# A change to a kernel

A Trainium2 kernel in raw Bass. Each change is traced through the code before it is run; then its result is given, and at the end why.

## The inputs

From the reference program:

~~~python
D_MODEL = 1024
BATCH = 1
SEQ = 512
DEPTH = 2
GRID_W = 64
N_HEADS = 16
N_KV_HEADS = 4
HEAD_DIM = D_MODEL // N_HEADS
GROUP = N_HEADS // N_KV_HEADS
Q_BLOCK = 128
ROPE_THETA = 10000.0
ATTN_QKV = N_HEADS * HEAD_DIM + 2 * N_KV_HEADS * HEAD_DIM
GLA_HEADS = 4
GLA_DK = D_MODEL // 2 // GLA_HEADS
GLA_DV = D_MODEL // GLA_HEADS
GLA_QK = GLA_HEADS * GLA_DK
GLA_V = GLA_HEADS * GLA_DV
GATE_RANK = 16
GATE_TAU = 16.0
GLA_CHUNK = 64
GLA_IN = 2 * GLA_QK + 2 * GLA_V + 2 * GATE_RANK
D_FF = 4 * D_MODEL
N_MIXERS = 2
N_ATTN = (DEPTH + 1) // 2
N_GLA = DEPTH // 2
EPS = 1e-6
DEPTH_2 = 1
CHUNK = 64
HEAD_DIM_2 = 64
A_HEADS = 4
A_LEFT_CHUNKS = 8
A_MAX_REL = 128
B_HEADS = 4
C_HEADS = 4
IDX_HEADS = 4
IDX_DIM = 64
TOPK_MAX = 256
N_BRANCH = 3
MIX_W = 256
D_FF_2 = 2816
CONV_W = 3
NEG = -1e30
N_IN = sum(COL_SIZES)
_drawn_inputs = setup_inputs
def setup_inputs(seed=0):
    out = dict(first_inputs(seed))
    for name, value in second_inputs(seed + 1).items():
        if name != "x":
            out[name + "_2"] = value
    return out
def setup_inputs(seed=0):
    import zlib
    import numpy as np
    out = dict(_drawn_inputs(seed))
    spreads = {}
    factors = {'attn_q_norm': 5.477,
     'attn_k_norm': 5.869,
     'b_ada_2': 2.711,
     'b_gate_2': 27.701,
     'rel_table_2': 4.588,
     'conv_b_2': 8.0,
     'gla_b_gate': 2.755}
    for name, (base, spread) in spreads.items():
        noise = np.random.default_rng([zlib.crc32(name.encode()), seed]).standard_normal(out[name].shape)
        drawn = base * np.exp(spread * noise) if base else spread * noise
        out[name] = __import__('jax').numpy.asarray(drawn.astype(out[name].dtype))
    for name, factor in factors.items():
        out[name] = (out[name] * factor).astype(out[name].dtype)
    return out
~~~

## The kernel

This version passes the check below. Parts that the changes do not touch are left out, as marked.

~~~python
from contextlib import ExitStack
import numpy as np
import concourse.bass as bass
import concourse.mybir as mybir
F32 = mybir.dt.float32
F32R = mybir.dt.float32r
ALU = mybir.AluOpType
ACT = mybir.ActivationFunctionType
AX = mybir.AxisListType.X
P = 128
S = 512
D = 1024
KT = D // P
TT = S // P
# ... lines 15 to 50 left out
    _at += _n
N_PRM = _at
IDENT, HALVES, ROT_A, ROT_B, CAUSAL, ADMIT = (P * i for i in range(6))
RESET = 6 * P
N_CON = RESET + S
def build(nc, xT_d, wb_d, ada_d, prm_d, con_d, rope_d, gup_d, rel_d, sel_d, out_d):
    with ExitStack() as ctx:
        def sb(name, shape, dt=F32, scope=ctx):
            return scope.enter_context(nc.sbuf_tensor(name, shape, dt))
        def sem(name):
# ... lines 61 to 67 stand in the diff
        w_hi = sb("w_hi", [P, 2, 2048], F32R)
        w_lo = sb("w_lo", [P, 2, 2048], F32R)
        with ExitStack() as scope:
            sb("con_pad0", [P, HALVES], F32, scope)
            con_r = sb("con_r", [P, 2 * P], F32R, scope)
            sb("con_pad1", [P, 3 * P], F32, scope)
            sel_r = sb("sel_r", [P, 4 * P], F32R, scope)
        con = sb("con", [P, N_CON])
        prm = sb("prm", [P, N_PRM])
        ones = sb("ones", [P, P])
        modT = sb("modT", [P, 48])
        gain2 = sb("gain2", [P, 4, KT])
        sq = sb("sq", [P, 2, 1024])
        with ExitStack() as scope:
            cum2 = sb("cum2", [P, S], F32R, scope)
        rstd = sb("rstd", [P, S])
        identr = sb("identr", [P, P], F32R)
        ps = ctx.enter_context(nc.psum_tensor("ps", [P, 8, S], F32))
        trow = sq[:].rearrange("p a (b s) -> p (a b) s", s=S)
        def pc(name, i=0, n=1):
            return prm[:, PRM[name] + i:PRM[name] + i + n]
        cact = pc("c", 0, KT)
        def mat(at):
            return con[:, at:at + P]
        def scoped(specs):
            with ExitStack() as scope:
                return {n: sb(n, s, d, scope) for n, s, d in specs}
# ... lines 95 to 108 stand in the diff
            ("m_xhi", [P, KT, S], F32R), ("m_xlo", [P, KT, S], F32R)])
        with ExitStack() as scope:
            gl = {n: sb(n, s, F32, scope) for n, s in [
                ("g_q", [P, 2, GLA_H, S]), ("g_k", [P, 2, GLA_H, S]), ("g_v", [P, TT, D]), ("g_r", [P, KT, S]),
                ("g_a", [P, 2, TT, P]), ("g_dec", [P, 2, GLA_H, NCH]), ("g_tot", [P, GLA_H, NCH]), ("g_dec2", [P, 2, GLA_H, TT])]}
            with ExitStack() as s2:
                gl.update({n: sb(n, s, F32, s2) for n, s in [
                    ("g_x", [P, GLA_H, S]), ("g_t", [P, GLA_H, S]), ("g_z", [32, S]), ("g_up", [32, 2, S])]})
            with ExitStack() as s2:
                gl.update({n: sb(n, s, F32, s2) for n, s in [
                    ("g_s", [P, 2, TT, GLA_DV]), ("g_kd", [P, 2, S]), ("g_kt", [P, 2, TT, P])]})
        with ExitStack() as scope:
            mx = {n: sb(n, s, d, scope) for n, s, d in [("x_yhi", [P, 6, S], F32R)]}
            with ExitStack() as s2:
                mx.update({n: sb(n, s, F32, s2) for n, s in [("x_pad", [P, 2, S]), ("x_braw", [P, 4, 256])]})
            mx["x_ylo"] = sb("x_ylo", [P, 6, S], F32R, scope)
# ... lines 125 to 127 left out
            mx["x_gate0"] = sb("x_gate0", [P, 3, 1024], F32, scope)
            with ExitStack() as s2:
                mx.update({n: sb(n, s, F32R, s2) for n, s in [("c_q2", [P, 4, S]), ("c_kh", [P, 1, S]), ("c_kl", [P, 1, S])]})
            mx["x_gate1"] = sb("x_gate1", [P, 3, 1024], F32, scope)
            with ExitStack() as s2:
                mx["x_mask"] = sb("x_mask", [P, 9 * P], F32, s2)
            mx["x_mask_r"] = sb("x_mask_r", [P, 9 * P], F32R, scope)
# ... lines 135 to 142 left out
            with ExitStack() as s2:
                mx.update({n: sb(n, s, d, s2) for n, s, d in [
                    ("x_mhi", [P, KT, S], F32R), ("x_mlo", [P, KT, S], F32R), ("x_m", [P, 2, 1024], F32)]})
        ff = scoped([
            ("y", [P, KT, S], F32), ("f_hi", [P, 2, 2, S], F32R), ("f_lo", [P, 2, 2, S], F32R),
            ("f_c", [P, 2, 1024], F32), ("f_r", [P, 2, 1024], F32), ("f_prm", [P, 2, 8], F32)])
        y = ff["y"]
        x_in = [sem(f"x_in{c}") for c in range(4)]
        prm_in, con_in, rope_in, rope2_in, gup_in = map(sem, ("prm_in", "con_in", "rope_in", "rope2_in", "gup_in"))
        ones_set, ident_set = sem("ones_set"), sem("ident_set")
        w_in = [sem("w_in0"), sem("w_in1")]
        hi_done, split_done = sem("hi_done"), sem("split_done")
        block_done = sem("block_done")
        n_sq, n_ssq, n_std, n_fold = sem("n_sq"), sem("n_ssq"), sem("n_std"), sem("n_folded")
        n_row, n_hi, n_app, n_gained = sem("n_row"), sem("n_hi"), sem("n_app"), sem("n_gained")
        chain = sem("dve_chain")
        achain = sem("act_chain")
        out_st = sem("out_st")
# ... lines 161 to 169 left out
        def split_hi(act, b, slot):
# ... lines 171 to 173 left out
            act.activation(w_hi[:, slot], w_raw[:, slot], ACT.Copy).then_inc(hi_done, 1)
        def _land(b, slot):
            return 16 * (b // 2 + 1) if isinstance(b, int) else (b - slot) * 8 + 16
        def split_lo(dve, b, slot):
            dve.wait_ge(hi_done, b + 1)
            dve.tensor_tensor(w_lo[:, slot], w_raw[:, slot], w_hi[:, slot].bitcast(F32), ALU.subtract).then_inc(split_done, 1)
        def quarter_hi(act, b, slot, i):
# ... lines 181 to 183 left out
            w = slice(512 * i, 512 * i + 512)
            ins = act.activation(w_hi[:, slot, w], w_raw[:, slot, w], ACT.Copy)
            if i == 3:
                ins.then_inc(hi_done, 1)
        def quarter_lo(dve, b, slot, i):
            if i == 0:
                dve.wait_ge(hi_done, b + 1)
            w = slice(512 * i, 512 * i + 512)
            ins = dve.tensor_tensor(w_lo[:, slot, w], w_raw[:, slot, w], w_hi[:, slot, w].bitcast(F32), ALU.subtract)
# ... lines 193 to 200 left out
        def three(pe, out, w, h, start, stop):
            pe.matmul(out, w[0], h[0], start=start, stop=False)
            pe.matmul(out, w[0], h[1], start=False, stop=False)
            return pe.matmul(out, w[1], h[0], start=False, stop=stop)
        def wtile(slot, at):
            return w_hi[:, slot, at:at + P], w_lo[:, slot, at:at + P]
        def pe_block(pe, b, slot, hh, pair, rows=None, ntiles=2, each=None, tiles=range(KT)):
            pe.wait_ge(split_done, b + 1)
            for k in tiles:
# ... lines 210 to 213 left out
                for n in range(ntiles):
                    last = three(pe, ps[:, 2 * pair + n, :], wtile(slot, k * 256 + n * P),
                                 (hh[0][:, k, :], hh[1][:, k, :]), k == 0, k == KT - 1)
            return last.then_inc(block_done, 1) if KT - 1 in tiles else last
        def pe_token_block(pe, b, slot, pair, width=256, count=True, after=None):
            pe.wait_ge(split_done, b + 1)
            for t in range(TT):
                out = ps[:, 2 * pair + t // 2, (t % 2) * 256:(t % 2) * 256 + width]
                for k in range(KT):
                    rows = slice(t * P, (t + 1) * P)
                    w = slice(k * 256, k * 256 + width)
                    pe.matmul(out, h_hi[:, k, rows], w_hi[:, slot, w], start=k == 0, stop=False)
                    pe.matmul(out, h_lo[:, k, rows], w_hi[:, slot, w], start=False, stop=False)
                    last = pe.matmul(out, h_hi[:, k, rows], w_lo[:, slot, w], start=False, stop=k == KT - 1)
# ... lines 228 to 230 left out
        two = lambda ap: ap.rearrange("p (a s) -> p a s", a=2)
# ... lines 232 to 234 left out
        def squares(n):
            return {5: mx["x_sq"], 7: ff["f_c"]}.get(n, sq)
# ... lines 237 to 244 left out
        n_half = sem("n_half")
        def third_square(n):
            return (ff["f_r"][:, 1] if n == 8 else ml["m_r"][:, 0]).rearrange("p (a s) -> p a s", a=2)
        def act_square(act, n, j, src):
# ... lines 249 to 268 left out
            if n == 4:
                for i in range(2):
                    ins = act.activation(to[:, i, :], src[:, 2 * j + i, :], ACT.Square, scale=G_ROOT[:, 2 * j + i:2 * j + i + 1])
            else:
                ins = act.activation(to, src[:, 2 * j:2 * j + 2, :], ACT.Square)
# ... lines 274 to 295 left out
        def dve_fold(dve, n):
            dve.wait_ge(n_sq, 4 * n + 3)
            dve.wait_ge(n_fold, 2 * FOLDED.index(n) + 1)
            dve.tensor_tensor(two(sq[:, 0]), two(sq[:, 0]), third_square(n), ALU.add).then_inc(n_fold, 1)
# ... lines 300 to 306 left out
        def act_norm_h(act, n, m, bank, shift=None):
            act_std(act, n, bank)
            for k in range(KT):
                act.wait_ge(n_row, 8 * m + k + 1)
                if shift is None:
                    act.activation(h_hi[:, k, :], trow[:, k % 4], ACT.Copy).then_inc(n_hi, 1)
                else:
                    act.activation(h_hi[:, k, :], trow[:, k % 4], ACT.Identity, bias=shift[:, k:k + 1]).then_inc(n_hi, 1)
        def dve_norm_h(dve, n, m, gain, shift=None):
            dve_rstd(dve, n)
            for k in range(KT + 1):
                if k < KT:
                    if k >= 4:
                        dve.wait_ge(n_app, 8 * n + k - 3)
                    dve.scalar_tensor_tensor(out=trow[:, k % 4], in0=x[:, k, :], scalar=gain[:, k:k + 1], in1=rstd[:],
                                             op0=ALU.mult, op1=ALU.mult).then_inc(n_row, 1)
                if k >= 1:
# ... lines 324 to 327 left out
                    if shift is None:
                        dve.tensor_tensor(h_lo[:, i, :], trow[:, i % 4], hi, ALU.subtract).then_inc(n_app, 1)
                    else:
                        dve.scalar_tensor_tensor(out=h_lo[:, i, :], in0=trow[:, i % 4], scalar=shift[:, i:i + 1], in1=hi,
                                                 op0=ALU.add, op1=ALU.subtract).then_inc(n_app, 1)
        def dve_norm_x(dve, n, gain, k):
            if k == 0:
                dve_rstd(dve, n)
            dve.scalar_tensor_tensor(out=x[:, k, :], in0=x[:, k, :], scalar=gain[:, k:k + 1], in1=X_R4[:],
                                     op0=ALU.mult, op1=ALU.mult).then_inc(n_app, 1)
        def both_gains_dve(dve):
            gf = pc("final", 0, KT)
            dve.memset(EPS2, EPS * EPS)
            dve.tensor_tensor(G_ROOT, gf, gf, ALU.mult)
            dve.tensor_tensor(G_BOTH, gf, gain2[:, 0, :], ALU.mult).then_inc(g_both, 1)
# ... lines 343 to 347 left out
        g_both = sem("g_both")
        def dve_norm_add(dve, n, gain):
            dve_rstd(dve, n)
            for k in range(KT + 1):
                if k < KT:
                    if k >= 4:
                        dve.wait_ge(n_app, 8 * n + k - 3)
                    dve.scalar_tensor_tensor(out=trow[:, k % 4], in0=y[:, k, :], scalar=gain[:, k:k + 1], in1=rstd[:],
                                             op0=ALU.mult, op1=ALU.mult).then_inc(y_row, 1)
# ... lines 357 to 360 left out
        y_row = sem("y_row")
        ynorms = {6: 0, 8: 1}
        proj_ev = sem("proj_ev")
        def mlp_hi(act, i, j):
            for k in (2 * j, 2 * j + 1):
                act.activation(ml["m_xhi"][:, k, :], x[:, k, :], ACT.Copy, scale=pc("norm_mlp", 8 * i + k)).then_inc(n_gained, 1)
        def mlp_lo(dve, i, j):
            for k in (2 * j, 2 * j + 1):
                dve.wait_ge(n_gained, 8 * i + k + 1)
                dve.scalar_tensor_tensor(out=ml["m_xlo"][:, k, :], in0=x[:, k, :], scalar=pc("norm_mlp", 8 * i + k),
                                         in1=ml["m_xhi"][:, k, :].bitcast(F32), op0=ALU.mult, op1=ALU.subtract).then_inc(n_app, 1)
        def proj_pair(i, j):
            return 3 if j == 0 else j % 2
        def pe_proj(pe, i, b0, hh, n, bank, each, tiles=range(KT)):
            for j in range(4):
# ... lines 376 to 378 left out
                pe_block(pe, b, b % 2, hh, proj_pair(i, j), each=each if j == 0 else None, tiles=tiles if j == 0 else range(KT))
# ... lines 380 to 394 left out
        def dve_proj(dve, i, b0, dst, add):
            for j in range(4):
                b = b0 + j
                dve.wait_ge(block_done, b + 1)
                d = dst[:, 2 * j:2 * j + 2, :]
                if add:
                    dve.tensor_tensor(d, d, pair_(proj_pair(i, j)), ALU.add).then_inc(proj_ev, 1)
                    dve.wait_ge(proj_ev, 4 * i + j + 1)
                    mlp_lo(dve, i, j)
                else:
                    dve.tensor_copy(d, pair_(proj_pair(i, j))).then_inc(proj_ev, 1)
# ... lines 406 to 423 stand in the diff
            return at_[name][:].rearrange("p (g r) s -> p g r s", r=2)[:, :, r, :]
        def v_heads(name, r):
            return at_[name][:].rearrange("p t (g r) n -> p t g r n", r=2)[:, :, :, r, 64 * r:64 * r + 64]
        def v_tokens(r):
            return ps[:, 2:4, :].rearrange("p a (b g r d) -> p (a b) g r d", b=2, g=2, r=2)[:, :, :, r, :]
        def attn_pe(pe):
            def aux(a):
                if a == 0:
                    pe.wait_ge(con_in, 16)
                pe.wait_ge(a_raw, a + 1)
# ... lines 434 to 440 stand in the diff
                if j >= 2:
                    pe.wait_ge(a_raw, j - 1)
                if j == V_BLOCK:
                    pe_token_block(pe, b, b % 2, (j + 1) % 2, after=lambda t: aux(j - 1) if t == 0 else None)
                elif j == 0 or j > V_BLOCK:
                    pe_block(pe, b, b % 2, HH, (j + 1) % 2, rows=0 if j == 0 else None)
                else:
                    pe_block(pe, b, b % 2, HH, (j + 1) % 2, tiles=range(2))
                    aux(j - 1)
                    pe_block(pe, b, b % 2, HH, (j + 1) % 2, tiles=range(2, KT))
            def scores(u):
                h, qt = divmod(u, TT)
                if u == 0:
                    pe.wait_ge(a_rs, LAST)
                    pe.wait_ge(a_dup, 64)
                    pe.wait_ge(a_ready, 2)
                if u == 4 * TT:
                    pe.wait_ge(a_ready, LAST)
                if u == 12 * TT:
                    pe.wait_ge(a_ready, LAST + 1)
                if u >= 4:
                    pe.wait_ge(a_exp, u - 3)
                kv = 2 * (h // 8) + h % 2
                q = at_["a_q2"][:, h, qt * P:(qt + 1) * P]
                pe.matmul(ps[:, 4 + u % 4, :], q, at_["a_kh"][:, kv, :], start=True, stop=False)
                pe.matmul(ps[:, 4 + u % 4, :], q, at_["a_kl"][:, kv, :], start=False, stop=True).then_inc(a_S, 1)
# ... lines 467 to 473 stand in the diff
                for c in range(TT):
                    w = slice(c * P, (c + 1) * P)
                    last = pe.transpose(ps[:, 2 + u % 2, w], trow[:, u % 4, w], identr[:].bitcast(F32))
                last.then_inc(a_T, 1)
            def values(u):
# ... lines 479 to 491 stand in the diff
                if s < NU:
                    scores(s)
                if s == 2:
                    aux(LAST)
                if s == NU + 3:
                    pe.wait_ge(a_exp, NU)
                    project(range(2))
                if s >= A_LAG:
                    values(s - A_LAG)
                if 0 <= s - 3 < NU:
                    turn(s - 3)
            project(range(2, KT - 1))
        def attn_act(act):
            def evacuate(a):
                j = BLOCK_OF[a]
                act.wait_ge(block_done, B_QKV + j + 1)
                if a >= 1:
# ... lines 509 to 515 stand in the diff
                if a >= 1:
                    act.wait_ge(a_rows, a)
                at = 0 if a == LAST else 4
                alink(act, act.activation(two(at_["a_rs"][:]), ps[:, at:at + 2, :], ACT.Ln, bias=pc("eps"), scale=1.0 / HD))
                act.activation(at_["a_rs"][:], at_["a_rs"][:], ACT.Exp, scale=-0.5).then_inc(a_rs, 1)
            def q_hi(a):
# ... lines 522 to 533 stand in the diff
                if j >= 1:
                    q_hi(j - 1)
                root(j)
            take_v()
            next_hi(act, B_QKV + V_BLOCK + 2, (B_QKV + V_BLOCK) % 2)
            q_hi(LAST - 1)
            def probs(u):
                act.wait_ge(a_top, u // 2 + 1)
# ... lines 542 to 547 stand in the diff
                    act.wait_ge(a_on, h - 1)
                inv = at_["a_inv"][own[h % 2]]
                act.activation(inv, ps[own[1 - h % 2], h % 2, :], ACT.Ln).then_inc(a_ln, 1)
                act.wait_ge(a_ln, h + 1)
                act.activation(inv, inv, ACT.Exp, scale=-1.0).then_inc(a_inv_s, 1)
# ... lines 553 to 571 stand in the diff
            def cosine(a):
                dve.wait_ge(a_raw, a + 1)
                if a == 0:
# ... lines 575 to 590 stand in the diff
            def low(a, r):
# ... lines 592 to 598 stand in the diff
                    at = slice(2 * a - 2, 2 * a)
                    ins = dve.tensor_tensor(a_q2[own[1 - r], at, r, :], rot, a_q2[own[r], at, r, :].bitcast(F32), ALU.subtract)
                if r == 1:
# ... lines 602 to 607 stand in the diff
                if j < V_BLOCK:
                    cosine(j)
                    sine(j)
                    rotated(j)
                    rooted(j)
            def top(u):
# ... lines 614 to 638 stand in the diff
                    sine(LAST)
                if s == 10:
                    rotated(LAST)
                if s == 12:
                    rooted(LAST)
                if s in (16, 18):
                    low(LAST, s // 2 - 8)
# ... lines 646 to 652 stand in the diff
                    pool.wait_ge(a_rows, a - 1)
                for i in range(4):
                    to, of = slice(32 * i, 32 * i + 32), slice(32 * (i ^ 1), 32 * (i ^ 1) + 32)
                    pool.dma_start(at_["a_sw"][to, a % 2], at_["a_g"][of, a % 2]).then_inc(a_swap[a % 2], 16)
            swap(0)
            swap(1)
            pool.wait_ge(a_ready, 1)
            for name in ("a_kh", "a_kl"):
                for r in range(2):
                    kv = kv_heads(name, r)
# ... lines 663 to 671 stand in the diff
            if not (isinstance(u, int) and u < 2):
                pe.wait_ge(m_relu, c - 1)
            pe_block(pe, b, slot, (ml["m_xhi"], ml["m_xlo"]), par, rows=rows, each=each)
        def mlp_out(pe, i, u, par, b, slot, after=None):
            c = MLP_UNITS * i + u
            pe.wait_ge(m_lo, c + 1)
            pe.wait_ge(split_done, b + 1)
            for q in range(4):
                if not (isinstance(u, int) and u == 0 and q < 2):
                    pe.wait_ge(m_add, 4 * c + q - 1)
                for k in range(2):
                    for n in range(2):
                        last = three(pe, ps[:, 4 + 2 * (q % 2) + n, :], wtile(slot, k * 1024 + (2 * q + n) * P),
# ... lines 685 to 711 left out
        def mlp_act_in(act, i, u, par, b, slot, more=True):
# ... lines 713 to 716 left out
            r = two(ml["m_r"][:, par])
            act.activation(ml["m_hi"][:, par], r, ACT.Square)
            act.activation(r, r, ACT.Square).then_inc(m_hi, 1)
# ... lines 720 to 747 left out
        def mlp_dve_in(dve, i, u, par, b, slot, prev=True):
# ... lines 749 to 755 left out
            dve.scalar_tensor_tensor(out=two(r), in0=pair_(par), scalar=0.0, in1=rstd[:].unsqueeze(1).to_broadcast([P, 2, S]),
                                     op0=ALU.max, op1=ALU.mult).then_inc(m_relu, 1)
# ... lines 758 to 763 left out
            dve.tensor_tensor(ml["m_lo"][:, par], r.rearrange("p (a s) -> p a s", a=2), ml["m_hi"][:, par].bitcast(F32),
                              ALU.subtract).then_inc(m_lo, 1)
# ... lines 766 to 784 left out
        g_ev, g_ev2, g_log, g_xr, g_x2, g_b, g_e1, g_e2, g_qk = map(sem, (
            "g_ev", "g_ev2", "g_logits", "g_x_ready", "g_soft", "g_cum", "g_exp", "g_expn", "g_qk"))
        g_aT, g_ac, g_qi, g_am, g_kd, g_kT, g_kc, g_ckv, g_st, g_O, g_sq, g_ss, g_rt, g_oh, g_ol, g_row = map(sem, (
            "g_aT", "g_a_copied", "g_q_inter", "g_a_masked", "g_kd_s", "g_kT", "g_kt_s", "g_ckv", "g_states", "g_O", "g_sq",
            "g_ss", "g_root", "g_o_hi", "g_o_lo", "g_row"))
        g_or = sem("g_o_rooted")
# ... lines 791 to 876 left out
        def gla_act(act, b0):
# ... lines 878 to 895 left out
            def turned(h):
                for d in range(2):
# ... lines 898 to 900 left out
                    act.activation(gl["g_kt"][:, d], ps[:, half_of(h) + 2 * d + 1, :].rearrange("p (t k) -> p t k", t=TT), ACT.Copy).then_inc(g_kc, 1)
            for j in range(N_GLA):
                b = b0 + j
                act.wait_ge(block_done, b + 1)
                if j == 0:
                    act.activation(gl["g_z"][:], ps[0:32, 0, :], ACT.Copy).then_inc(g_ev, 1)
                elif j < 5:
                    t, i = ("g_q", 2 * (j - 1)) if j < 3 else ("g_k", 2 * (j - 3))
                    act.activation(gl[t][:, 0, i:i + 2, :], pair_(j % 2), ACT.Copy, scale=GLA_DK ** -0.5 if j < 3 else 1.0).then_inc(g_ev, 1)
                elif j < 9:
                    c = 256 * (j - 5)
                    act.activation(gl["g_v"][:, :, c:c + 256], pair_(j % 2).rearrange("p a (b n) -> p (a b) n", n=256), ACT.Copy).then_inc(g_ev, 1)
# ... lines 913 to 927 left out
            for h in range(GLA_H):
# ... lines 929 to 933 left out
                act.activation(two(sq[:, 0]), ps[:, half_of(h):half_of(h) + 2, :], ACT.Square).then_inc(g_sq, 1)
# ... lines 935 to 941 left out
                for i in range(2):
                    act.wait_ge(g_row, 2 * h + i + 1)
                    act.activation(h_hi[:, 2 * h + i, :], gl["g_r"][:, 2 * h + i, :], ACT.Copy).then_inc(g_oh, 1)
        def gla_dve(dve, b0):
            def cumulate(d):
# ... lines 947 to 959 left out
                dve.tensor_tensor(first, first, half_totals(0), ALU.subtract if d == 0 else ALU.add).then_inc(g_b, 1)
            def scaled(d):
# ... lines 962 to 965 left out
                dve.tensor_tensor(qk("g_k", d), gl["g_k"][:, 0], gl["g_t"][:], ALU.mult).then_inc(g_qk, 1)
            def decayed(h):
                for d in range(2):
                    if h >= 1:
                        dve.wait_ge(g_kT, 2 * h)
                    dve.tensor_tensor(by_tile(gl["g_kd"][:, d]), by_tile(qk("g_k", d)[:, h, :]), half_decay(d, h, 1 - d), ALU.mult).then_inc(g_kd, 1)
            def queries(h):
                for d in range(2):
                    dve.wait_ge(g_aT, 2 * h + d + 1)
                    q = by_tile(qk("g_q", d)[:, h, :])
                    dve.tensor_tensor(q, q, half_decay(d, h, d), ALU.mult).then_inc(g_qi, 1)
# ... lines 977 to 1025 left out
            def gated(h):
                dve.wait_ge(g_or, h + 1)
                for i in range(2):
                    r = gl["g_r"][:, 2 * h + i, :]
                    dve.tensor_tensor(r, r, sq[:, 1, i * S:(i + 1) * S], ALU.mult).then_inc(g_row, 1)
                for i in range(2):
# ... lines 1032 to 1034 left out
                    dve.tensor_tensor(h_lo[:, f, :], gl["g_r"][:, f, :], h_hi[:, f, :].bitcast(F32), ALU.subtract).then_inc(g_ol, 1)
# ... lines 1036 to 1056 left out
        ada_in, ada_row, ada_used, ada_sum, mod_set = [sem("ada_in0"), sem("ada_in1")], sem("ada_row"), sem("ada_used"), sem("ada_sum"), sem("mod_set")
        c_set, ada_acc_s = sem("c_set"), sem("ada_acc_s")
        def ada_pool(pool, half):
# ... lines 1060 to 1065 left out
            for j in range(j0, j0 + HALF_ADA):
                pool.wait_ge(ada_in[j % 2], 16 * (j // 2 + 1))
                for k in range(KT):
# ... lines 1069 to 1072 left out
                    pool.tensor_scalar(ml["ada_t"][:, k % 2], w, cact[:, k:k + 1], None, ALU.mult).then_inc(ada_row, 1)
# ... lines 1074 to 1083 left out
        def ada_pe(pe, half):
            pe.wait_ge(ada_acc_s, KT * HALF_ADA * (half + 1))
# ... lines 1086 to 1088 left out
        def ada_dve(dve, half):
            dve.wait_ge(ada_sum, half + 1)
# ... lines 1091 to 1096 left out
            dve.wait_ge(mod_set, half + 1)
        x_raw, x_aux, x_rot, x_tok, x_wi = map(sem, ("x_raw", "x_aux", "x_rot_s", "x_tokens", "x_weights"))
        i_S, i_relu, i_acc, f_raw, f_soft, f_row, bias_in, sel_in = map(sem, (
            "i_scores", "i_relu", "i_acc", "f_raw", "f_soft", "f_row", "bias_in", "sel_in"))
        x_consts, x_bset, x_bhi, x_bias, x_cosd = map(sem, ("x_constants", "x_bias_set", "x_bias_hi", "x_bias_lo", "x_cos_done"))
        c_hi, c_lo, m_set = map(sem, ("c_hi", "c_lo", "mask_set"))
        x_khi, x_klo, x_qhi, x_qlo, x_v, x_ones, x_dup = map(sem, (
            "x_k_hi", "x_k_lo", "x_q_hi", "x_q_lo", "x_values", "x_ones", "x_dup"))
        X_S, X_top, X_exp, X_T, X_pt, X_PV, X_ln, X_inv, X_on, X_oh, X_ol = map(sem, (
            "x_scores", "x_max", "x_exp", "x_turned", "x_p_turned", "x_pv", "x_ln", "x_inv", "x_o_norm", "x_o_hi", "x_o_lo"))
        t_raw, t_sig, t_use, t_sum, t_hi, t_lo, t_br = map(sem, (
            "t_raw", "t_gate", "t_used", "t_merged", "t_hi", "t_lo", "t_branch"))
        SCORES = [(qt, h) for qt in range(1, TT) for h in range(4)]
# ... lines 1110 to 1140 left out
        def mix_pe(pe, b0):
# ... lines 1142 to 1161 left out
            def index_score(i):
                qt, h = SCORES[i]
# ... lines 1164 to 1203 left out
            def scores(u):
                f, hh, qt = u // 16, u // TT % 4, u % TT
# ... lines 1206 to 1244 left out
            def values(u):
                g, qt = u // TT, u % TT
# ... lines 1247 to 1293 left out
        def mix_act(act, b0):
            def tokens(pair, n0, n1):
                return pair_(pair).rearrange("p a (b n) -> p (a b) n", n=256)[:, :, n0:n1]
            def raw(a, j, pair):
# ... lines 1298 to 1300 left out
                act.activation(two(mx["x_g"][:]), pair_(pair), ACT.Copy).then_inc(x_raw, 1)
            def keys(i, pair, r):
                act.activation(by_parity("b_k2", r)[own[r]], pair_(pair)[own[r]], ACT.Copy).then_inc(x_khi, 1)
            def queries(i, pair, r):
                act.activation(by_parity("b_q2", r)[own[r]], pair_(pair)[own[r]], ACT.Copy, scale=HD ** -0.5).then_inc(x_qhi, 1)
            def values_of(pair):
                act.wait_ge(x_ones, 2)
                src = tokens(pair, 0, 256).rearrange("p t (g r d) -> p t g r d", g=2, r=2)
                dst = mx["b_v"][:].rearrange("p t (g r) n -> p t g r n", r=2)
                for r in range(2):
                    act.activation(dst[:, :, :, r, 64 * r:64 * r + 64], src[:, :, :, r, :], ACT.Copy).then_inc(x_v, 1)
# ... lines 1312 to 1315 left out
            act.activation(mx["c_kh"][:], two(mx["x_rot"][:])[:, 0:1, :], ACT.Copy).then_inc(c_hi, 1)
            act.wait_ge(block_done, b0 + 3)
            act.activation(F_LOG, ps[0:4, 6, :], ACT.Identity, bias=pc("b_forget")[0:4]).then_inc(f_raw, 1)
            act.activation(C_WI, tokens(0, 132, 136), ACT.Copy, scale=0.5).then_inc(x_wi, 1)
# ... lines 1320 to 1338 left out
            act.activation(BIAS_HI, BIAS_RAW, ACT.Copy).then_inc(x_bhi, 1)
# ... lines 1340 to 1348 left out
            for r in range(2):
                act.activation(by_parity("c_q2", r)[own[r]], two(mx["x_rot"][own[r]]), ACT.Copy, scale=HD ** -0.5).then_inc(c_hi, 1)
# ... lines 1351 to 1359 left out
            def turned(u):
# ... lines 1361 to 1364 left out
                act.activation(x_pt[:, u % 2, 0:n], ps[:, 3, 0:n], ACT.Copy).then_inc(X_pt, 1)
            def inverse(g):
                pair, r = g // 2, g % 2
                act.wait_ge(X_PV, TT * (g + 1))
                if pair >= 2:
                    act.wait_ge(X_ol, pair - 1)
                inv = mx["x_o"][own[r], pair % 2, :]
                act.activation(inv, ps[own[1 - r], 6 + r, :], ACT.Ln).then_inc(X_ln, 1)
                act.wait_ge(X_ln, g + 1)
                act.activation(inv, inv, ACT.Exp, scale=-1.0).then_inc(X_inv, 1)
            def out_hi(pair):
                act.wait_ge(X_on, 2 * pair + 2)
                act.activation(mx["x_yhi"][:, y_tile(pair), :], mx["x_o"][:, pair % 2, :], ACT.Copy).then_inc(X_oh, 1)
# ... lines 1378 to 1417 left out
        def mix_dve(dve, b0):
            def rope(a):
# ... lines 1420 to 1432 left out
                rot, g = two(mx["x_rot"][:]), two(mx["x_g"][:])
                if a == 0:
                    dve.tensor_tensor(rot[:, 0, :], rot[:, 0, :], g[:, 0, :], ALU.add)
                    dve.tensor_tensor(mx["x_ki"][:, 0, :], rot[:, 1, :], g[:, 1, :], ALU.add).then_inc(x_rot, 1)
# ... lines 1437 to 1439 left out
                elif a == 1:
                    dve.tensor_tensor(mx["x_qi"][:], rot, g, ALU.add).then_inc(x_rot, 1)
                else:
                    dve.tensor_tensor(rot, rot, g, ALU.add).then_inc(x_rot, 1)
            def c_queries_lo():
                dve.wait_ge(x_rot, 3)
                for r in range(2):
                    dve.wait_ge(c_hi, r + 2)
                    dve.scalar_tensor_tensor(out=by_parity("c_q2", r)[own[1 - r]], in0=two(mx["x_rot"][own[r]]), scalar=HD ** -0.5,
                                             in1=by_parity("c_q2", r)[own[r]].bitcast(F32), op0=ALU.mult, op1=ALU.subtract).then_inc(c_lo, 1)
# ... lines 1450 to 1462 left out
            def forget():
# ... lines 1464 to 1470 left out
                dve.tensor_tensor(CUM2[32:36], CUM, CUM2[0:4].bitcast(F32), ALU.subtract).then_inc(f_row, 1)
            def index_scores():
                dve.wait_ge(x_wi, 1)
                for i, (qt, h) in enumerate(SCORES):
# ... lines 1475 to 1478 left out
                    if h == 0:
                        dve.tensor_scalar(sc, trow[:, i % 3, 0:n], w, None, ALU.mult).then_inc(i_acc, 1)
                    else:
                        dve.scalar_tensor_tensor(out=sc, in0=trow[:, i % 3, 0:n], scalar=w, in1=sc, op0=ALU.mult, op1=ALU.add).then_inc(i_acc, 1)
# ... lines 1483 to 1485 left out
            def top_k(r0, r1):
                for r in range(r0, r1):
                    at = [0, 0]
                    for i, qt in enumerate(TURNS[r]):
                        dve.max(X_M8[:, 8 * i:8 * i + 8], mask_of(qt)).then_inc(chain, 1)
                        links["d"] += 1
                        at[i] = links["d"]
                    for i, qt in enumerate(TURNS[r]):
                        dve.wait_ge(chain, at[i])
                        dve.match_replace(mask_of(qt), X_M8[:, 8 * i:8 * i + 8], mask_of(qt), TAKEN).then_inc(chain, 1)
                        links["d"] += 1
                    dve.wait_ge(chain, links["d"])
                    for qt in TURNS[r]:
                        if sum(turn.count(qt) for turn in TURNS[:r + 1]) == TOPK // 8:
                            dve.tensor_scalar(mask_r(qt), mask_of(qt), TAKEN, NEG, ALU.not_equal, ALU.mult).then_inc(m_set, 1)
            def keys_lo(i, pair, r):
                dve.wait_ge(x_khi, 2 * i + r + 1)
                dve.tensor_tensor(by_parity("b_kl", r)[own[r]], pair_(pair)[own[r]], by_parity("b_k2", r)[own[r]].bitcast(F32), ALU.subtract).then_inc(x_klo, 1)
            def queries_lo(i, pair, r):
                dve.wait_ge(x_qhi, 2 * i + r + 1)
                dve.scalar_tensor_tensor(out=by_parity("b_q2", r)[own[1 - r]], in0=pair_(pair)[own[r]], scalar=HD ** -0.5,
                                         in1=by_parity("b_q2", r)[own[r]].bitcast(F32), op0=ALU.mult, op1=ALU.subtract).then_inc(x_qlo, 1)
# ... lines 1508 to 1528 left out
            def normed(g):
                pair, r = g // 2, g % 2
                dve.wait_ge(X_inv, g + 1)
                o = mx["x_o"][own[r], pair % 2, :]
                dve.tensor_tensor(o, ps[own[r], 6 + r, :], o, ALU.mult).then_inc(X_on, 1)
# ... lines 1534 to 1548 left out
        def mix_pool(pool, b0):
            def low(b):
# ... lines 1551 to 1553 left out
                pool.tensor_tensor(w_lo[:, s_], w_raw[:, s_], w_hi[:, s_].bitcast(F32), ALU.subtract).then_inc(split_done, 1)
            def twice(i):
                for name, ready in (("b_k2", x_khi), ("b_kl", x_klo)):
                    for r in range(2):
                        pool.wait_ge(ready, 2 * i + r + 1)
                        k = by_parity(name, r)
                        pool.dma_start(k[own[1 - r]], k[own[r]]).then_inc(x_dup, 16)
            def out_lo(pair):
                pool.wait_ge(X_oh, pair + 1)
                t = y_tile(pair)
                pool.tensor_tensor(mx["x_ylo"][:, t, :], mx["x_o"][:, pair % 2, :], mx["x_yhi"][:, t, :].bitcast(F32), ALU.subtract).then_inc(X_ol, 1)
# ... lines 1565 to 1573 left out
            pool.tensor_tensor(BIAS_LO, BIAS_RAW, BIAS_HI.bitcast(F32), ALU.subtract).then_inc(x_bias, 1)
# ... lines 1575 to 1629 left out
        def merge_act(act, b0):
# ... lines 1631 to 1642 left out
            def merged(p):
                act.wait_ge(t_sum, p + 1)
                act.activation(mx["x_mhi"][:, 2 * p:2 * p + 2, :], two(mx["x_m"][:, p % 2]), ACT.Copy).then_inc(t_hi, 1)
# ... lines 1646 to 1665 left out
        def merge_dve(dve, b0):
            def merge(p):
                m = mx["x_m"][:, p % 2]
                for br in range(3):
# ... lines 1670 to 1679 left out
                    dve.tensor_tensor(two(out), two(g), pair_(BRANCH_PAIR[p][br]), ALU.mult).then_inc(t_use, 1)
# ... lines 1681 to 1686 left out
            def low(p):
                dve.wait_ge(t_sum, p + 1)
                dve.wait_ge(t_hi, p + 1)
                dve.tensor_tensor(mx["x_mlo"][:, 2 * p:2 * p + 2, :], two(mx["x_m"][:, p % 2]), mx["x_mhi"][:, 2 * p:2 * p + 2, :].bitcast(F32),
                                  ALU.subtract).then_inc(t_lo, 1)
# ... lines 1692 to 1711 left out
        f_pr, f_ce, f_t1, f_conv, f_ge, f_gm, f_hs, f_ls, f_out, f_add, y_zero = map(sem, (
# ... lines 1713 to 1718 left out
        def ffn_down(pe, u, b, slot, after=None):
# ... lines 1720 to 1750 left out
        def ffn_act(act, b0, n):
            def unit(u, b, d, first=False, last=False):
# ... lines 1753 to 1767 left out
                act.activation(ff["f_hi"][:, p_], two(ff["f_r"][:, p_]), ACT.Copy).then_inc(f_hs, 1)
# ... lines 1769 to 1781 left out
        def ffn_dve(dve, b0):
            def params(u, d):
                at = PRM["conv"]
                src = prm[:, at + 8 * u:at + 8 * u + 8] if isinstance(u, int) else prm[:, bass.ds(u * 8 + at, 8)]
                dve.tensor_scalar(ff["f_prm"][:, d % 2, :], src, 1.0, None, ALU.mult).then_inc(f_pr, 1)
# ... lines 1787 to 1795 left out
            def unit(u, b, d, first=False, last=False):
# ... lines 1797 to 1814 left out
                dve.tensor_tensor(two(ff["f_r"][:, p_]), two(ff["f_c"][:, p_]), pair_(1), ALU.mult).then_inc(f_gm, 1)
# ... lines 1816 to 1822 left out
                dve.tensor_tensor(ff["f_lo"][:, p_], two(ff["f_r"][:, p_]), ff["f_hi"][:, p_].bitcast(F32), ALU.subtract).then_inc(f_ls, 1)
# ... lines 1824 to 1853 left out
def program(nc, block, e):
# ... lines 1855 to 1858 left out
    def _(sp):
# ... lines 1860 to 1866 left out
        sp.dma_start(e["at_"]["a_cos"][:], e["rope_d"][0]).then_inc(e["rope_in"], 16)
        sp.dma_start(e["at_"]["a_sin"][:], e["rope_d"][1]).then_inc(e["rope_in"], 16)
# ... lines 1869 to 1947 left out
    def _(dve):
# ... lines 1949 to 1954 left out
        dve.tensor_copy(e["identr"][:], e["mat"](IDENT)).then_inc(e["ident_set"], 1)
# ... lines 1956 to 1977 left out
    def _(pe):
# ... lines 1979 to 1981 left out
        e["pe_proj"](pe, 0, B_WO0, e["a_out"], 1, 6, lambda k: pe.wait_ge(e["a_ol"], k + 1), tiles=(KT - 1,))
# ... lines 1983 to 2061 left out
    for at, half in ((ROT_A, 16), (ROT_B, 32)):
# ... lines 2063 to 2108 left out
~~~

## The check

Each version is built for the chip and then run in the instruction-level simulator with its race detector on. The run must end, and the outputs must be finite and agree with the reference within bounds. A version can fail by a data race, a semaphore race, a deadlock, NaN or inf, wrong values, a read of memory that it has not written, or a refusal by the build. The simulator fills memory that was never written with NaN and refuses most reads of bytes that still belong to an earlier tile. The race detector takes semaphore waits and drains, with what follows from them, as order. Queue order serves between TensorE's matmuls and transposes, except in the row-tile case below; on another engine it does not order a compute instruction's write after an earlier compute instruction's read, whatever the distance. It also counts as data races, when nothing orders them, two engines on one PSUM bank and 32-partition quadrant, reads included; two matmuls from different row tiles of one tiling mode into one bank and quadrant; and two Pool instructions in which different Q7 cores both read or both write the same 16 partitions, the cores being counted from each operand's start partition. A wait on an engine's compute instruction covers its earlier compute instructions. Most reads of SBUF or PSUM bytes last written under another tensor's name are refused, padding included.

## Change 1, to the kernel above

~~~diff
--- before.py
+++ after.py
@@ -61,7 +61,8 @@
             return ctx.enter_context(nc.semaphore(name))
         x = sb("x", [P, KT, S])
         with ExitStack() as scope:
-            p_turned = sb("p_turned", [P, KT, S], F32, scope)
+            p_hi = sb("p_hi", [P, KT, S], F32R, scope)
+            p_lo = sb("p_lo", [P, KT, S], F32R, scope)
         h_hi = sb("h_hi", [P, KT, S], F32R)
         h_lo = sb("h_lo", [P, KT, S], F32R)
         w_raw = sb("w_raw", [P, 2, 2048])
@@ -95,14 +96,14 @@
         with ExitStack() as scope:
             at_ = {n: sb(n, s, d, scope) for n, s, d in [
                 ("a_q2", [P, 16, S], F32R), ("a_kh", [P, 4, S], F32R), ("a_kl", [P, 4, S], F32R),
-                ("a_v", [P, TT, 4, P], F32), ("a_nmax", [P, 64], F32)]}
+                ("a_vh", [P, TT, 4, P], F32R), ("a_vl", [P, TT, 4, P], F32R), ("a_nmax", [P, 64], F32), ("a_inv", [P, S], F32)]}
             with ExitStack() as s2:
                 at_.update({n: sb(n, s, F32, s2) for n, s in [
-                    ("a_sq", [P, 1024]), ("a_g", [P, 2, 1024]), ("a_sw", [P, 2, 1024]), ("a_rot", [P, 2, 1024]), ("a_rs", [P, 1024]),
+                    ("a_g", [P, 2, 1024]), ("a_sw", [P, 2, 1024]), ("a_rot", [P, 1024]), ("a_rs", [P, 1024]),
                     ("a_cos", [P, S]), ("a_sin", [P, S])]})
             with ExitStack() as s2:
                 at_.update({n: sb(n, s, F32, s2) for n, s in [
-                    ("a_pad0", [P, 2, 1024]), ("a_o", [P, 2, S]), ("a_pad1", [P, 1024]), ("a_inv", [P, S])]})
+                    ("a_pad0", [P, 1024]), ("a_o", [P, 2, S]), ("a_pad1", [P, 1024]), ("a_p", [P, 2, S])]})
         ml = scoped([
             ("m_hi", [P, 2, 2, S], F32R), ("m_lo", [P, 2, 2, S], F32R), ("m_r", [P, 2, 1024], F32),
             ("ada_w", [P, 2, 2048], F32), ("ada_t", [P, 2, 256], F32), ("ada_acc", [P, HALF_ADA, 256], F32),
@@ -406,18 +407,21 @@
                 if j < 3:
                     next_lo(dve, b + 2, b % 2)
         a_raw, a_aux, a_rs, a_rows, a_qhi, a_ready, a_vset, a_v_in, a_dup = map(sem, (
-            "a_raw", "a_aux", "a_rs_s", "a_rows", "a_qhi", "a_ready", "a_vset", "a_v_in", "a_dup"))
+            "a_raw", "a_aux", "a_rs_s", "a_rows", "a_qhi", "a_ready", "a_vset", "a_v_hi", "a_dup"))
+        a_v_lo, a_th, a_tl = map(sem, ("a_v_lo", "a_p_hi", "a_p_lo"))
         a_swap = (sem("a_swapped0"), sem("a_swapped1"))
         a_S, a_top, a_exp, a_T, a_pt, a_PV, a_ln, a_inv_s, a_on, a_oh, a_ol = map(sem, (
             "a_scores", "a_max", "a_exp", "a_turned", "a_p_turned", "a_pv", "a_ln", "a_inv_s", "a_o_norm", "a_o_hi", "a_o_lo"))
         V_BLOCK, LAST = 4, 4
+        def squared(a):
+            return at_["a_sw"][:, 1] if a == LAST else sq[:, 0]
         BLOCK_OF = (0, 1, 2, 3, 5)
         twice_row = lambda row: row.unsqueeze(1).to_broadcast([P, 2, S])
         NU = 4 * 16
         a_q2 = at_["a_q2"][:].rearrange("p (t r) s -> p t r s", r=2)
         a_out = (a_q2[:, :, 0, :], a_q2[:, :, 1, :])
         own = (slice(0, 64), slice(64, P))
-        A_LAG = 8
+        A_LAG = 10
         def a_pair(j):
             return pair_((j + 1) % 2)
         def kv_heads(name, r):
@@ -434,7 +438,7 @@
                 if a >= 1:
                     pe.wait_ge(a_rs, a)
                 for i in range(2):
-                    last = pe.matmul(ps[:, (0 if a == LAST else 4) + i, :], mat(HALVES), at_["a_sq"][:, i * S:(i + 1) * S], start=True, stop=True)
+                    last = pe.matmul(ps[:, (0 if a == LAST else 4) + i, :], mat(HALVES), squared(a)[:, i * S:(i + 1) * S], start=True, stop=True)
                 last.then_inc(a_aux, 1)
             for j in range(N_QKV):
                 b = B_QKV + j
@@ -467,7 +471,7 @@
             def turn(u):
                 if u == 0:
                     pe.wait_ge(ident_set, 1)
-                    pe.wait_ge(a_v_in, 2)
+                    pe.wait_ge(a_v_lo, 2)
                 pe.wait_ge(a_exp, u + 1)
                 if u >= 2:
                     pe.wait_ge(a_pt, u - 1)
@@ -479,13 +483,15 @@
                 h, c = divmod(u, TT)
                 if u == 0:
                     pe.wait_ge(a_rs, LAST + 1)
+                    pe.wait_ge(a_v_lo, 2)
                 if c == 0:
-                    pe.wait_ge(a_pt, TT * h + TT)
+                    pe.wait_ge(a_tl, TT * h + TT)
                     if h >= 2:
                         pe.wait_ge(a_on, h - 1)
                 kv = 2 * (h // 8) + h % 2
                 half = slice(TT * (h % 2), TT * (h % 2) + TT)
-                pe.matmul(ps[:, h % 2, :], at_["a_v"][:, c, kv, :], p_turned[:, half, :][:, c, :], start=c == 0, stop=c == TT - 1).then_inc(a_PV, 1)
+                three(pe, ps[:, h % 2, :], (at_["a_vh"][:, c, kv, :], at_["a_vl"][:, c, kv, :]),
+                      (p_hi[:, half, :][:, c, :], p_lo[:, half, :][:, c, :]), c == 0, c == TT - 1).then_inc(a_PV, 1)
             def project(tiles):
                 pe_block(pe, B_WO0, B_WO0 % 2, a_out, proj_pair(0, 0), each=lambda k: pe.wait_ge(a_ol, k + 1), tiles=tiles)
             for s in range(NU + A_LAG):
@@ -509,7 +515,7 @@
                     act.wait_ge(a_aux, a)
                 if a >= 2:
                     act.wait_ge(a_rows, a - 1)
-                act.activation(two(at_["a_sq"][:]), a_pair(j), ACT.Square)
+                act.activation(two(squared(a)), a_pair(j), ACT.Square)
                 act.activation(two(at_["a_g"][:, a % 2]), a_pair(j), ACT.Copy, scale=pc("kg" if a == 0 else "qg")).then_inc(a_raw, 1)
             def root(a):
                 act.wait_ge(a_aux, a + 1)
@@ -522,12 +528,12 @@
                 act.wait_ge(a_rows, a + 1)
                 for r in range(2):
                     dst = kv_heads("a_kh", r)[own[r]] if a == 0 else a_q2[own[r], 2 * a - 2:2 * a, r, :]
-                    act.activation(dst, two(at_["a_rot"][own[r], a % 2]), ACT.Copy).then_inc(a_qhi, 1)
+                    act.activation(dst, two(at_["a_rot"][own[r]]), ACT.Copy).then_inc(a_qhi, 1)
             def take_v():
                 act.wait_ge(block_done, B_QKV + V_BLOCK + 1)
-                act.wait_ge(a_vset, 1)
+                act.wait_ge(a_vset, 2)
                 for r in range(2):
-                    act.activation(v_heads("a_v", r), v_tokens(r), ACT.Copy).then_inc(a_v_in, 1)
+                    act.activation(v_heads("a_vh", r), v_tokens(r), ACT.Copy).then_inc(a_v_in, 1)
             for j in range(V_BLOCK):
                 evacuate(j)
                 next_hi(act, B_QKV + j + 2, (B_QKV + j) % 2)
@@ -542,6 +548,13 @@
                 if u >= 4:
                     act.wait_ge(a_T, u - 3)
                 act.activation(trow[:, u % 4], ps[:, 4 + u % 4, :], ACT.Exp, bias=at_["a_nmax"][:, u:u + 1]).then_inc(a_exp, 1)
+            def rounded(u):
+                h, qt = divmod(u, TT)
+                act.wait_ge(a_pt, u + 1)
+                if qt == 0 and h >= 2:
+                    act.wait_ge(a_PV, TT * (h - 1))
+                half = slice(TT * (h % 2), TT * (h % 2) + TT)
+                act.activation(p_hi[:, half, qt * P:(qt + 1) * P], at_["a_p"][:, u % 2, :].rearrange("p (c q) -> p c q", q=P), ACT.Copy).then_inc(a_th, 1)
             def inverse(h):
                 act.wait_ge(a_PV, TT * (h + 1))
                 if h >= 2:
@@ -553,19 +566,21 @@
             def out_hi(t):
                 act.wait_ge(a_on, 2 * t + 2)
                 act.activation(a_q2[:, t, 0, :], at_["a_o"][:, t % 2, :], ACT.Copy).then_inc(a_oh, 1)
-            for s in range(NU + 11):
+            for s in range(NU + 13):
                 if 0 <= s - 2 < NU:
                     probs(s - 2)
+                if 0 <= s - 5 < NU:
+                    rounded(s - 5)
                 if s == 0:
                     evacuate(LAST)
                 if s == 4:
                     root(LAST)
                 if s == 14:
                     q_hi(LAST)
-                if s >= 12 and s % TT == 0:
-                    inverse((s - 12) // TT)
-                if s >= 18 and s % 8 == 2:
-                    out_hi((s - 18) // 8)
+                if s >= 14 and s % TT == 2:
+                    inverse((s - 14) // TT)
+                if s >= 20 and s % 8 == 4:
+                    out_hi((s - 20) // 8)
                 if 6 <= s < 10:
                     quarter_hi(act, B_WO0 + 1, (B_WO0 + 1) % 2, s - 6)
         def attn_dve(dve):
@@ -575,16 +590,16 @@
                     dve.wait_ge(rope_in, 32)
                 if a >= 2:
                     dve.wait_ge(a_qhi, 2 * a - 2)
-                dve.tensor_tensor(two(at_["a_rot"][:, a % 2]), two(at_["a_g"][:, a % 2]), twice_row(at_["a_cos"][:]), ALU.mult)
+                dve.tensor_tensor(two(at_["a_rot"][:]), two(at_["a_g"][:, a % 2]), twice_row(at_["a_cos"][:]), ALU.mult)
             def sine(a):
                 dve.wait_ge(a_swap[a % 2], 64 * (a // 2 + 1))
                 sw = two(at_["a_sw"][:, a % 2])
                 link(dve, dve.tensor_tensor(sw, sw, twice_row(at_["a_sin"][:]), ALU.mult))
             def rotated(a):
-                rot = at_["a_rot"][:, a % 2]
+                rot = at_["a_rot"][:]
                 link(dve, dve.tensor_tensor(rot, rot, at_["a_sw"][:, a % 2], ALU.add))
             def rooted(a):
-                rot = at_["a_rot"][:, a % 2]
+                rot = at_["a_rot"][:]
                 dve.wait_ge(a_rs, a + 1)
                 dve.scalar_tensor_tensor(out=rot, in0=rot, scalar=1.0 if a == 0 else HD ** -0.5,
                                          in1=at_["a_rs"][:], op0=ALU.mult, op1=ALU.mult).then_inc(a_rows, 1)
@@ -592,7 +607,7 @@
                 if r == 0:
                     dve.wait_ge(a_rows, a + 1)
                 dve.wait_ge(a_qhi, 2 * a + r + 1)
-                rot = two(at_["a_rot"][own[r], a % 2])
+                rot = two(at_["a_rot"][own[r]])
                 if a == 0:
                     ins = dve.tensor_tensor(kv_heads("a_kl", r)[own[r]], rot, kv_heads("a_kh", r)[own[r]].bitcast(F32), ALU.subtract)
                 else:
@@ -602,6 +617,11 @@
                     ins.then_inc(a_ready, 1)
             for j in range(V_BLOCK + 1):
                 next_lo(dve, B_QKV + j + 2, (B_QKV + j) % 2)
+                if j == V_BLOCK:
+                    dve.wait_ge(a_vset, 2)
+                    for r in range(2):
+                        dve.wait_ge(a_v_in, r + 1)
+                        dve.tensor_tensor(v_heads("a_vl", r), v_tokens(r), v_heads("a_vh", r).bitcast(F32), ALU.subtract).then_inc(a_v_lo, 1)
                 if j >= 1:
                     for r in range(2):
                         low(j - 1, r)
@@ -614,25 +634,23 @@
                 dve.wait_ge(a_S, u + 2)
                 dve.tensor_reduce(at_["a_nmax"][:, u:u + 2], ps[:, 4 + u % 4:6 + u % 4, :], AX, ALU.max, negate=True).then_inc(a_top, 1)
             def turned(u):
-                h, qt = divmod(u, TT)
                 dve.wait_ge(a_T, u + 1)
-                if qt == 0 and h >= 2:
-                    dve.wait_ge(a_PV, TT * (h - 1))
-                half = slice(TT * (h % 2), TT * (h % 2) + TT)
-                dve.tensor_copy(p_turned[:, half, qt * P:(qt + 1) * P], ps[:, 2 + u % 2, :].rearrange("p (c q) -> p c q", q=P)).then_inc(a_pt, 1)
+                if u >= 2:
+                    dve.wait_ge(a_tl, u - 1)
+                dve.tensor_copy(at_["a_p"][:, u % 2, :], ps[:, 2 + u % 2, :]).then_inc(a_pt, 1)
             def normed(h):
                 t, r = divmod(h, 2)
                 dve.wait_ge(a_inv_s, h + 1)
                 if t >= 2:
                     dve.wait_ge(a_ol, t - 1)
                 dve.tensor_tensor(at_["a_o"][own[r], t % 2, :], ps[own[r], r, :], at_["a_inv"][own[r]], ALU.mult).then_inc(a_on, 1)
-            for s in range(NU + 10):
+            for s in range(NU + 12):
                 if s >= 2 and s % 2 == 0 and s - 2 < NU:
                     top(s - 2)
                 if 0 <= s - 4 < NU:
                     turned(s - 4)
-                if s >= 13 and s % TT == 1:
-                    normed((s - 13) // TT)
+                if s >= 15 and s % TT == 3:
+                    normed((s - 15) // TT)
                 if s == 6:
                     cosine(LAST)
                 if s == 8:
@@ -646,7 +664,8 @@
                 if 20 <= s < 24:
                     quarter_lo(dve, B_WO0 + 1, (B_WO0 + 1) % 2, s - 20)
         def attn_pool(pool):
-            pool.memset(at_["a_v"][:], 1.0).then_inc(a_vset, 1)
+            for r in range(2):
+                pool.memset(at_["a_vh" if r == 0 else "a_vl"][:].bitcast(F32), 1.0 - r).then_inc(a_vset, 1)
             def swap(a):
                 pool.wait_ge(a_raw, a + 1)
                 if a >= 2:
@@ -663,9 +682,21 @@
                     pool.dma_start(kv[own[1 - r]], kv[own[r]]).then_inc(a_dup, 16)
             for a in range(2, LAST + 1):
                 swap(a)
-            for t in range(KT):
+            def lower(u):
+                h, qt = divmod(u, TT)
+                pool.wait_ge(a_th, u + 1)
+                half = slice(TT * (h % 2), TT * (h % 2) + TT)
+                w = slice(qt * P, (qt + 1) * P)
+                pool.tensor_tensor(p_lo[:, half, w], at_["a_p"][:, u % 2, :].rearrange("p (c q) -> p c q", q=P),
+                                   p_hi[:, half, w].bitcast(F32), ALU.subtract).then_inc(a_tl, 1)
+            def out_low(t):
                 pool.wait_ge(a_oh, t + 1)
                 pool.tensor_tensor(a_q2[:, t, 1, :], at_["a_o"][:, t % 2, :], a_q2[:, t, 0, :].bitcast(F32), ALU.subtract).then_inc(a_ol, 1)
+            for s in range(NU + 14):
+                if 0 <= s - 6 < NU:
+                    lower(s - 6)
+                if s >= 21 and s % 8 == 5:
+                    out_low((s - 21) // 8)
         m_relu, m_hi, m_lo, m_out, m_add = map(sem, ("m_relu", "m_hi_s", "m_lo_s", "m_out", "m_add"))
         def mlp_in(pe, i, u, par, b, slot, rows=None, each=None):
             c = MLP_UNITS * i + u
~~~

### Trace

1. The hunks, in order.
- Allocation: `p_turned` (F32) becomes `p_hi` and `p_lo`, both [P, 8, 512] F32R, in a closed scope ahead of `h_hi`, `h_lo`.
- `at_`: `a_v` becomes `a_vh`, `a_vl` (F32R); `a_inv` moves to the outer scope; `a_sq` goes; `a_rot` shrinks from [P, 2, 1024] to [P, 1024]; the second sub-scope gains `a_p` [P, 2, 512], `a_pad0` shrinks.
- Semaphores `a_v_lo`, `a_th`, `a_tl`; `squared(a)` is `sq[:, 0]`, or `a_sw[:, 1]` for LAST; `A_LAG` 8 to 10.
- `aux` reads `squared(a)`.
- `turn(0)` waits on `a_v_lo`.
- `values` uses `three`, waits on `a_tl` and `a_v_lo`.
- `evacuate` squares into `squared(a)`.
- `q_hi` reads the single `a_rot`; `take_v` writes `a_vh`, waits `a_vset >= 2`.
- New `rounded(u)` on ScalarE: `a_p` to `p_hi`; loop offsets shift by 2.
- `cosine`, `rotated`, `rooted`, `low` use the single `a_rot`; the wait `a_qhi >= 2a - 2` is unchanged.
- VectorE writes `a_vl` at `j == V_BLOCK`.
- `turned` copies banks 2, 3 into `a_p[:, u % 2]`.
- GpSimd: two memsets through `.bitcast(F32)`, new `lower(u)`, `out_low` interleaved.

2. Layout after the common outer tensors, per partition. First sub-scope: `a_g` 0-8 KiB, `a_sw` 8-16, `a_rot` 16-20, `a_rs` 20-24, `a_cos` 24-26, `a_sin` 26-28. Second: `a_pad0` 0-4, `a_o` 4-8, `a_pad1` 8-12, `a_p` 12-16. So `a_o` lies on `a_g[:, 1]`, `a_p` on `a_sw[:, 1]`.
Size of `at_`: before 32+8+8+8+0.25+36 = 92.25 KiB; after 32+8+8+8+8+0.25+2+28 = 94.25 KiB. The `gl` scope alone holds 16+16+16+16+4 = 68 plus about 25, some 93 KiB. Growth is near 2 KiB; the full total cannot be formed. `p_hi` and `p_lo` lie exactly on `h_hi` and `h_lo`, no growth.

3. Is the single `a_rot` overwritten while ScalarE still reads it? VectorE loop, trip j: `next_lo`, then `low(j - 1, 0)`, `low(j - 1, 1)`, then `cosine(j)`. `low(a, r)` has `dve.wait_ge(a_qhi, 2 * a + r + 1)`. At j = 1 `low(0, 1)` waits `a_qhi >= 2`: both `q_hi(0)` reads are complete before `cosine(1)`. At j = 3 `low(2, 1)` waits 6. For LAST, `low(3, 1)` waits 8 before the second loop. The ScalarE side closes on the wait in `low`.

4. Is `a_rot` overwritten while VectorE's own `low` reads it? At j = 1 `low(0, 0)` and `low(0, 1)` read `rot = two(at_["a_rot"][own[r]])`. The next VectorE instruction is `cosine(1)`, which writes all of `a_rot`. Its waits: `a_raw >= 2`, and nothing else for a = 1. `a_raw = 2` comes from `evacuate(1)`, which waits `block_done` of block 1 and `a_aux >= 1`; block 1 waits `split_done >= B_QKV + 2`, raised before `low(0)`. In ScalarE order `evacuate(1)` precedes `q_hi(0)`, which `low(0)` awaits, so `a_raw = 2` cannot depend on `low(0)`. `low(0, 1)` increments `a_ready`, and VectorE has no printed wait on `a_ready`. The check does not take queue order on VectorE as ordering a write after an earlier read. In the passing code `cosine(1)` wrote slot 1 and `low(0)` read slot 0; the reuse at `cosine(2)` followed `evacuate(2)`, block 2 being independent, but the linked `sine(1)`, `rotated(1)` waits covered `low(0)`. Now no such wait lies between: an unordered write after read, repeated at j = 2 and j = 3. For LAST, `evacuate(LAST)` follows block 5, split on VectorE before `low(3)`; but `turned(0)` waits `a_T`, from scores that waited `a_ready >= 2` only, so `cosine(LAST)` against `low(3)` appears open as well.

5. `sq[:, 0]` as the square buffer, aliasing `trow` rows 0, 1. `evacuate(0)` waits block 0 done, which used all `h_lo` tiles, the last readers of `trow` (the `rows=0` wait lines are left out). `evacuate(a)` waits `a_aux >= a`, ordering the next square after the matmul. `probs(0)` writes `trow[:, 0]` after `root(3)` waited `a_aux >= 4`. Closed by that wait.

6. `a_sw[:, 1]` used three ways. `evacuate(LAST)` writes it after `a_rows >= 3`, and `q_hi(3)` earlier waited `a_rows >= 4`, covering `rotated(3)`'s read. `aux(LAST)` reads it at PE step 2; `turn(0)` is at step 3, and its `a_T` increment covers the earlier matmul. `turned(1)` writes `a_p[:, 1]` (14-16 KiB) after `a_T >= 2`; `turned(0)` writes 12-14 KiB after `a_T >= 1`. LAST swaps use slot 0. Ordered through `a_T`.

7. `a_p` ring and `p_hi`/`p_lo`. `turned(u)` waits `a_tl >= u - 1`: `lower(u - 2)` complete, which waited `a_th >= u - 1`. `rounded(8)` waits `a_PV >= 4` before rewriting half 0; `lower(8)` inherits it through `a_th >= 9`. `values` at c = 0 waits `a_tl >= 4h + 4`. `p_hi` over `h_hi`: transposes follow all six projection blocks on TensorE. Sound.

8. Deadlock? PE step 10 runs `values(0)`, needing `lower(3)`, `rounded(3)` (ScalarE step 8), `turned(3)` (VectorE step 7), `turn(3)` (PE step 6). `lower(0)` on GpSimd comes after `swap(4)`, which needs `a_raw >= 5` at ScalarE step 0. `out_low(0)` at step 21 needs `out_hi(0)` (step 20), `normed(1)` (step 19), `inverse(1)` (step 18), `values(7)` (PE 17), `lower(7)` earlier. Last: `inverse(15)` at 74 < 77, `out_hi(7)` at 76, `normed(15)` at 75 < 76, `out_low(7)` at 77 < 78. No cycle.

9. Banks 2, 3 in the V split. ScalarE `take_v` reads `v_tokens(r)` from `ps[:, 2:4, :]` on all 128 partitions for r = 0, then r = 1. VectorE waits `a_v_in >= r + 1`, so at r = 0 it reads banks 2, 3 after only the first activation. The second activation, same banks and quadrants, is unordered with it. The Trainium skill, "PSUM — Partial Sum Buffer", states that ScalarE and VectorE reading one bank and quadrant together collide even on disjoint columns. A second race, later than step 4.

10. Operand types. `a_vh`, `a_vl` feed float32r matmuls; the value halves are written as F32R, the constant halves by `pool.memset(... .bitcast(F32), 1.0 - r)`. The passing code keeps separate F32R copies of constants (`identr`, `con_r`), yet the mixer fills `b_v` behind `x_ones` by lines left out. Whether the build refuses an F32-typed writer here, the Trainium skill does not say. The two memsets touch different tensors, each core on its own partitions. `lower` has SBUF operands only, all starting at partition 0.

11. Weighing. Two races follow from printed lines: `cosine(1)` over `low(0)` on `a_rot`, met first, and the ScalarE/VectorE reads of banks 2, 3. Both are flagged on any schedule. A build refusal over the memset type or space would come earlier but is only possible. The forecast is a data race.

Verdict before the run: it fails with a data race (chance of passing: 3 in 100).

### Result

The version failed with a data race.

~~~text
RaceCondition: Single-core race (core 0)
WRITE(a_rot) without proper synchronization with prior op READ(a_rot) which is DVE instruction #26, but this WRITE is only synchronized with DVE instructions through #24.
Prior Instruction I-3441 : DVE TensorTensor wait:S[a_qhi]>=1 out=[dt.float32r@a_kl_set:[[2048, 64], [1024, 2], [1, 512]]] in=[dt.float32@a_rot_set:[[1024, 64], [1, 1024]], dt.float32@a_kh_set:[[2048, 64], [1024, 2], [1, 512]]] op=AluOpType.subtract 
Current Instruction I-3445 : DVE TensorTensor wait:S[a_raw]>=2 out=[dt.float32@a_rot_set:[[1024, 128], [1, 1024]]] in=[dt.float32@a_g_set+1024:[[2048, 128], [1, 1024]], dt.float32@a_cos_set:[[512, 128], [0, 2], [1, 512]]] op=AluOpType.mult 
~~~

## Trying a fix

Step 4 found it: I-3445 is `cosine(1)`, waiting only on `a_raw` >= 2, and writes `a_rot` over instruction #26's read in `low(0)`, while its knowledge of DVE ends at #24. A repair must make `cosine(a)` wait for `low(a - 1, 1)`, whose `a_ready` increment makes the count `a`.

~~~diff
--- before.py
+++ after.py
@@ -589,6 +589,6 @@
                 if a == 0:
                     dve.wait_ge(rope_in, 32)
-                if a >= 2:
-                    dve.wait_ge(a_qhi, 2 * a - 2)
+                if a >= 1:
+                    dve.wait_ge(a_ready, a)
                 dve.tensor_tensor(two(at_["a_rot"][:]), two(at_["a_g"][:, a % 2]), twice_row(at_["a_cos"][:]), ALU.mult)
             def sine(a):
~~~

The wait covers both reads of `low(a - 1)`, LAST included, and the `a_qhi` waits inside `low` already cover ScalarE, so the old wait is redundant. The increment is always earlier on VectorE: no deadlock. For the V reads, `next_lo` at `j == V_BLOCK` likely waits on the `hi_done` raised after both `take_v` activations, which would order them. The remaining risk is the moved `at_` layout against left-out prefetches. Chance of passing: 82 in 100.

The patched version passed the check.

The run confirms that the `a_ready` wait clears the race and that the build and simulator accept the rest; it was not run on a chip. The patch cures the fault and keeps the whole change, giving up any overlap of `cosine(a)` with `low(a - 1)`. The forecast's `next_lo` reading guesses at left-out lines. No hunk was tested alone.

## Why change 1 failed

The check's terms decide: off TensorE, queue order does not order a compute instruction's write after an earlier compute instruction's read.

Before the change, `cosine(1)` used the other slot. The reuse at `cosine(2)` followed `low(1, 0)`'s wait `a_qhi >= 3`, reached through `q_hi(1)`'s wait on `rooted(1)`, issued after `low(0)`.

Harm on a chip is not settled: the Trainium skill, "VectorE: DVE Perf Modes", measures stale same-engine reads after writes, the reverse case.

The trace in hindsight. The trace's forecast of a data race was right. Step 4 decided it.

- Step 4, `cosine(LAST)` "appears open as well": false. `turned(0)` waits `a_T`, which follows `a_exp >= 1`, then `a_top >= 1` from `top(0)`, issued after `low(3)`.
- Steps 9 and 11, "unordered with it", "Both are flagged": not borne out. The patched version keeps these lines and passed. `next_lo` for block `B_QKV + 6` precedes the `a_vl` write and likely waits `hi_done` from the `next_hi` issued after `take_v()` (both bodies left out).
- Step 2, "plus about 25, some 93": 8 + 8 + 2 + 4 = 22, about 90.

Step 4's account of the old protection rested on the unprinted `link`. The same overwrite at j = 2 and 3 was never reported by itself, since the run stopped at j = 1. The build accepted the memsets and the space.

To carry over. When a double buffer is reduced to one slot, check each rewrite against every reader of the previous contents, including readers on the writing engine, and find the wait or drain, at the rewrite or ahead of it, that covers them. Between TensorE's matmuls and transposes queue order serves, except for two matmuls from different row tiles of one tiling mode into one bank and quadrant. Before calling two accesses unordered, follow the waits of the instructions issued just ahead of the later one.
